# A change to a kernel

A Trainium2 kernel in raw Bass. Each change is traced through the code before it is run; then its result is given, and at the end why.

## The inputs

From the reference program:

~~~python
D_MODEL = 1024
BATCH = 1
SEQ = 512
DEPTH = 2
SWA_Q_HEADS = 8
SWA_KV_HEADS = 2
SWA_HEAD_DIM = 64
WINDOW = 128
ROT_DIM = SWA_HEAD_DIM // 4
ROPE_THETA = 500000.0
GDN_HEADS = 4
GDN_HEAD_DIM = 128
CONV_K = 4
GDN_CHUNK = 64
RET_HEADS = 4
RET_QK_DIM = 256
RET_V_DIM = 512
RET_CHUNK = 128
XPOS_THETA = 10000.0
N_GROUPS = 4
EXPERTS_PER_GROUP = 8
N_EXPERTS = N_GROUPS * EXPERTS_PER_GROUP
TOP_K = 2
D_EXPERT = 512
MOE_BLOCK = 128
EPS = 1e-6
SWA_Q_W = SWA_Q_HEADS * SWA_HEAD_DIM
SWA_KV_W = SWA_KV_HEADS * SWA_HEAD_DIM
GDN_W = GDN_HEADS * GDN_HEAD_DIM
EVEN_SPLITS = (SWA_Q_W, SWA_KV_W, SWA_KV_W, 3 * GDN_W, GDN_W, GDN_HEADS, GDN_HEADS)
EVEN_IN = SWA_Q_W + 2 * SWA_KV_W + 4 * GDN_W + 2 * GDN_HEADS
EVEN_MIX = SWA_Q_W + GDN_W
RET_QK_W = RET_HEADS * RET_QK_DIM
RET_V_W = RET_HEADS * RET_V_DIM
ODD_SPLITS = (RET_QK_W, RET_QK_W, RET_V_W, RET_V_W)
ODD_IN = 2 * RET_QK_W + 2 * RET_V_W
ODD_MIX = RET_V_W
kernel_name = 'hybrid_swa_gdn_retention_hmoe'
def setup_inputs(seed: int = 0) -> dict:
    key = jax.random.key(seed)
    ks = jax.random.split(key, 24)
    f32 = jnp.float32
    n_even = (DEPTH + 1) // 2
    n_odd = DEPTH // 2
    def normal(k, shape, scale):
        return jax.random.normal(k, shape, f32) * scale
    def gain(k, shape):
        return 1.0 + 0.02 * jax.random.normal(k, shape, f32)
    dt = jnp.exp(jax.random.uniform(ks[5], (n_even, GDN_HEADS), f32, np.log(1e-3), np.log(1e-1)))
    return {
        'x': normal(ks[0], (BATCH, SEQ, D_MODEL), 1.0),
        'ln_mix_even': gain(ks[1], (n_even, D_MODEL)),
        'w_in_even': normal(ks[2], (n_even, D_MODEL, EVEN_IN), D_MODEL ** -0.5),
        'conv_w_even': normal(ks[3], (n_even, CONV_K, 3 * GDN_W), CONV_K ** -0.5),
        'a_log_even': jnp.log(jax.random.uniform(ks[4], (n_even, GDN_HEADS), f32, 1.0, 16.0)),
        'dt_bias_even': dt + jnp.log(-jnp.expm1(-dt)),
        'q_gain_even': gain(ks[6], (n_even, SWA_HEAD_DIM)),
        'k_gain_even': gain(ks[7], (n_even, SWA_HEAD_DIM)),
        'sinks_even': normal(ks[8], (n_even, SWA_Q_HEADS), 1.0),
        'gdn_gain_even': gain(ks[9], (n_even, GDN_HEAD_DIM)),
        'w_out_even': normal(ks[10], (n_even, EVEN_MIX, D_MODEL), EVEN_MIX ** -0.5),
        'ln_mix_odd': gain(ks[11], (n_odd, D_MODEL)),
        'w_in_odd': normal(ks[12], (n_odd, D_MODEL, ODD_IN), D_MODEL ** -0.5),
        'w_out_odd': normal(ks[13], (n_odd, ODD_MIX, D_MODEL), ODD_MIX ** -0.5),
        'ln_ffn': gain(ks[14], (DEPTH, D_MODEL)),
        'w_router_group': normal(ks[15], (DEPTH, D_MODEL, N_GROUPS), D_MODEL ** -0.5),
        'b_router_group': normal(ks[16], (DEPTH, N_GROUPS), 0.01),
        'w_router_expert': normal(ks[17], (DEPTH, D_MODEL, N_EXPERTS), D_MODEL ** -0.5),
        'b_router_expert': normal(ks[18], (DEPTH, N_EXPERTS), 0.01),
        'w_gate': normal(ks[19], (DEPTH, N_EXPERTS, D_MODEL, D_EXPERT), D_MODEL ** -0.5),
        'w_up': normal(ks[20], (DEPTH, N_EXPERTS, D_MODEL, D_EXPERT), D_MODEL ** -0.5),
        'w_down': normal(ks[21], (DEPTH, N_EXPERTS, D_EXPERT, D_MODEL), D_EXPERT ** -0.5),
    }
def setup_inputs(seed=0):
    import zlib
    import numpy as np
    out = dict(_drawn_inputs(seed))
    spreads = {}
    factors = {'k_gain_even': 2.751}
    for name, (base, spread) in spreads.items():
        noise = np.random.default_rng([zlib.crc32(name.encode()), seed]).standard_normal(out[name].shape)
        drawn = base * np.exp(spread * noise) if base else spread * noise
        out[name] = jnp.asarray(drawn.astype(out[name].dtype))
    for name, factor in factors.items():
        out[name] = (out[name] * factor).astype(out[name].dtype)
    return out
~~~

## The kernel

This version passes the check below. Parts that the changes do not touch are left out, as marked.

~~~python
from contextlib import ExitStack
import numpy as np
import concourse.bass as bass
from concourse import mybir
F32 = mybir.dt.float32
F32R = mybir.dt.float32r
I32 = mybir.dt.int32
ALU = mybir.AluOpType
ACT = mybir.ActivationFunctionType
AX = mybir.AxisListType.X
P = 128
D = 1024
SEQ = 512
NT = SEQ // P
KT = D // P
EPS = 1e-6
BIG = 1e30
RING = 6
SLOT = 4096
# ... lines 20 to 24 left out
RH, RQ, RV = 4, 256, 512
NG, EPG, NE, DE = 4, 8, 32, 512
SLOTS = 64
NR = NG + NE
def constants():
    i = np.arange(P)
    same = (i[:, None] // CH) == (i[None, :] // CH)
    even = {
        "ident": np.eye(P),
        "ones": np.ones((P, P)),
        "before": i[:, None] < i[None, :],
        "cum": same & (i[:, None] <= i[None, :]),
        "chunk": same,
        "later": np.where(i[:, None] > i[None, :], BIG, 0.0),
    }
    r, c = i[:, None] % HB, np.arange(HB)[None, :]
    even["diag"] = r == c
    for lv in range(LEVELS - 1):
        b = 1 << lv
        even[f"level{lv}"] = (r // (2 * b) == c // (2 * b)) & ((r // b) % 2 == 1) & ((c // b) % 2 == 0)
    q, k = i[:, None], np.arange(2 * P)[None, :] - P
    even["window"] = np.where((q - k >= 0) & (q - k < P), 0.0, -BIG)
    half = ADH // 8
    inv = (np.float32(1.0) / np.float32(500000.0) ** (np.arange(half, dtype=np.float32) * np.float32(2.0) / np.float32(16))).astype(np.float32)
# ... lines 49 to 55 stand in the diff
    ang = (np.arange(SEQ, dtype=np.float32)[None, :] * freq[:, None]).astype(np.float32).astype(np.float64)
    odd["xcos"], odd["xsin"] = np.cos(ang), np.sin(ang)
    lg = np.log(1.0 - 2.0 ** (-5.0 - np.arange(RH)))
    kscale = RQ ** -0.5
    for h in range(RH):
        rel = np.arange(SEQ)[None, :] - i[:, None]
        odd[f"decay{h}"] = np.where(rel >= 0, np.exp(np.maximum(rel, 0) * lg[h]), 0.0) * kscale
    return even, odd
def columns(tables):
    at, n = {}, 0
    for name, a in tables.items():
        at[name] = (n, n + a.shape[1])
        n += a.shape[1]
    return at, n
def program(nc, x, ln_mix_even, w_in_even, conv_w_even, a_log_even, dt_bias_even, q_gain_even, k_gain_even,
# ... lines 71 to 78 left out
    with ctx:
        def sb(name, shape, dt=F32):
            return ctx.enter_context(nc.sbuf_tensor(name, shape, dt))
        def sem(name):
            return ctx.enter_context(nc.semaphore(name))
        def sb_twin(name, shape):
            at = -(-nc.sbuf_base // 32) * 32
# ... lines 86 to 88 left out
        X = sb("X", [P, NT, D])
# ... lines 90 to 94 left out
        rstd = sb("rstd", [P, NT])
        mhalf = sb("mhalf", [P, 64])
        WR = sb("WR", [P, KT, NR])
        br = sb("br", [P, NR])
# ... lines 99 to 102 left out
        AU, AU_r = sb_twin("AU", [P, 10 * P])
        PARAMS = 16 * 7
        PB = [ctx.enter_context(nc.psum_tensor(f"bank{i}", [P, 512], F32)) for i in range(8)]
        def const(name):
            a, b = ce[name]
            return CE[:, a:b]
        ident, ones = const("ident"), const("ones")
# ... lines 110 to 175 left out
        w_landed = [sem(f"w_landed{s}") for s in range(RING)]
        ident_in, consts_in, params_in, odd_in, router_in, gcol_in = (sem(s) for s in (
            "ident_in", "consts_in", "params_in", "odd_in", "router_in", "gcol_in"))
        gain_in = [sem(f"gain_in{i}") for i in range(2)]
        mhalf_set = sem("mhalf_set")
        turns = sem("turns")
        resid = sem("resid")
        ss_done, rstd_done, xn_done, tr_done, tr_out_a, tr_out_d = (sem(s) for s in (
            "ss_done", "rstd_done", "xn_done", "tr_done", "tr_out_a", "tr_out_d"))
        act_step, dve_step, pool_step = sem("act_step"), sem("dve_step"), sem("pool_step")
        S = {}
        def sg(name):
            if name not in S:
                S[name] = sem(name)
            return S[name]
        class Steps:
            def __init__(self, eng, s):
                self.eng, self.sem, self.n = eng, s, 0
# ... lines 194 to 201 stand in the diff
        def alone(eng):
            eng.sem_inc(turns, 1)
        R_EVEN, R_MOE0, R_ODD, R_MOE1 = 8, 12, 12 + 32, 12 + 32 + 4
        TR_OUT = (0, 16, 20, 36, 40)
        NORM_BANKS = {0: ((0, 1, 2, 3), (4, 5, 6, 7)), 2: ((6, 7, 4, 5), (6, 7, 4, 5))}
        def x_wait(eng, ph, t):
            if ph == 0:
                eng.wait_ge(sg(f"x_in{t}"), 16)
            else:
                eng.wait_ge(resid, [0, 2 * (t + 1), R_EVEN + t + 1, R_ODD - 8 + 2 * (t + 1)][ph])
# ... lines 212 to 221 left out
        def norm_act_out(act, ph, q):
            if q == 0:
                act.wait_ge(gain_in[ph // 2], 16)
                if ph:
                    act.wait_ge(*moe_wait(0, "y", NE))
            for k in range(KT):
                at, bank, gain = norm_at(ph, q, k)
                act.wait_ge(tr_done, 8 * ph + 4 * q + k // 2 + 1)
                act.activation((HTU if ph else HTU0)[at], bank, ACT.Copy, scale=gain).then_inc(tr_out_a, 1)
        def norm_pool(pool, ph, step, tiles=range(NT)):
            for t in tiles:
                if ph and t == 0:
                    pool.wait_ge(*((xn_done, NT), moe_wait(0, "routed", 1), (sg("r_zs"), NT * RH))[ph - 1])
                pool.wait_ge(ss_done, NT * ph + t + 1)
                step.then(pool.tensor_scalar(rstd[:, t:t + 1], sumsq[:, t:t + 1], 1.0 / D, EPS, ALU.mult, ALU.add))
                pool.tensor_tensor(rstd[:, t:t + 1], rstd[:, t:t + 1], mhalf[:, 0:1], ALU.pow).then_inc(rstd_done, 1)
        def gain_load(eng, i):
            eng.dma_start(gmix[:, i, :], gains[i][0].rearrange("(p k) -> p k", p=P)).then_inc(gain_in[i], 16)
        def norm_dve(dve, t):
            dve.wait_ge(rstd_done, t + 1)
            dve.tensor_scalar(XN[:, t, :], X[:, t, :], rstd[:, t:t + 1], None, ALU.mult).then_inc(xn_done, 1)
        def norm_dve_out(dve, ph, q, ks):
            for k in ks:
                at, bank, gain = norm_at(ph, q, k)
# ... lines 246 to 248 left out
                dve.scalar_tensor_tensor(HT_r[at], bank, gain, (HTU if ph else HTU0)[at].bitcast(F32), ALU.mult, ALU.subtract).then_inc(tr_out_d, 1)
        def norm_pe(pe, ph, tiles=range(NT)):
            for t in tiles:
# ... lines 252 to 258 left out
                for k in range(KT):
                    if ph and t == 0 and k % 2 == 0:
                        pe.wait_ge(*moe_wait(0, "added", 8 * (PAIRS - 1) + k // 2 + 1))
# ... lines 262 to 264 left out
        s_ = Carve(SCR, SCR_N)
# ... lines 266 to 299 left out
        def split_kvq_act(act, i):
            c, up, a = kvq_part(i)
            act.wait_ge(w_landed[c], landed(c))
            act.copy(up[:, a], slot_of(c)[:, a]).then_inc(sg("e_upper"), 1)
        def split_kvq_dve(dve, i):
            c, up, a = kvq_part(i)
            dve.wait_ge(sg("e_upper"), i + 1)
            dve.tensor_tensor(ring_r[:, c, a], slot_of(c)[:, a], up[:, a].bitcast(F32), ALU.subtract).then_inc(sg("kvq_lower"), 1)
        def gdn_part(a, n):
            return a.rearrange("p (k s n) -> p k s n", k=KT, s=4)[:, :, n % 4, :]
        def split_gdn_act(act, n):
# ... lines 311 to 319 left out
            act.copy(gdn_part(WU0, n), gdn_part(slot_of(c), n)).then_inc(sg("e_upper"), 1)
        def split_gdn_lower(eng, n):
# ... lines 322 to 324 left out
            eng.wait_ge(sg("e_upper"), E_GDN + n + 1)
            eng.tensor_tensor(gdn_part(ring_r[:, c % RING, :], n), gdn_part(slot_of(c), n), gdn_part(WU0, n).bitcast(F32), ALU.subtract).then_inc(sg("e_lower"), 1)
        def oute_part(i):
            return c_oute + i // 4, slice(i % 4 * SLOT // 4, (i % 4 + 1) * SLOT // 4)
        def split_oute_act(act, i):
# ... lines 330 to 332 left out
            act.copy(ring_r[:, 4 + i // 4, a], slot_of(c)[:, a]).then_inc(sg("e_upper"), 1)
        def attn_pe(pe):
# ... lines 335 to 352 left out
            pe.matmul(PB[1][:, 0:16], const("chunk"), g_val, start=True, stop=True).then_inc(sg("g_cum"), 1)
# ... lines 354 to 404 left out
        def attn_act(act, step):
            for n in range(8):
                t = n % 4
                act.wait_ge(sg("a_proj"), n + 1)
                if n < 4:
                    act.copy(A1[:, t, 512:776], PB[n][:, 0:264]).then_inc(sg("a_proj_out"), 1)
# ... lines 411 to 427 left out
            for t in range(NT):
                act.wait_ge(sg("a_qt"), t + 1)
                act.copy(qT[:, :, t * P:(t + 1) * P], PB[2 + t % 2][:, :].rearrange("p (j q) -> p j q", j=4)).then_inc(sg("a_qt_out"), 1)
            act.copy(kT, PB[6][:, :]).then_inc(sg("a_qt_out"), 1)
# ... lines 432 to 599 left out
        s_.n = mixed
        areas = dict(scr=s_, ht=Carve(HT[:, :, :].rearrange("p k n -> p (k n)"), KT * SEQ),
                     ring=Carve(ring[:, 2:4, :].rearrange("p a n -> p (a n)"), 2 * SLOT))
        def b512(first="scr"):
# ... lines 604 to 986 left out
        def products_dve(dve, h, step):
            H = heads[h]
            table = lambda name: const(name)[:, None, :].to_broadcast([P, NT, HB])
            step.wait()
# ... lines 991 to 995 left out
            step.wait()
            dve.tensor_tensor(H.Cc, H.Ec, table("level0"), ALU.mult).then_inc(sg("d_T"), 1)
            dve.wait_ge(sg("d_T"), nth(h, 0, LEVELS))
            dve.tensor_tensor(H.Tc, table("diag"), H.Cc, ALU.subtract).then_inc(sg("d_Tm"), 1)
# ... lines 1000 to 1009 left out
        def gdn_dve(dve, step):
            bc = lambda name, n=P: const(name)[:, None, :].to_broadcast([P, NT, n])
            sq4 = lambda bank, n=0: t4(bank[:, n * NT * HB:(n + 1) * NT * HB])
            def split_oute(i):
                c, a = oute_part(i)
                dve.wait_ge(sg("e_upper"), E_OUT + i + 1)
                dve.tensor_tensor(ring_r[:, c % RING, a], slot_of(c)[:, a], ring_r[:, 4 + i // 4, a].bitcast(F32), ALU.subtract).then_inc(sg("e_lower"), 1)
# ... lines 1017 to 1019 left out
            def later(h):
                H = heads[h]
                dve.wait_ge(*pair_stage("diff", h))
# ... lines 1023 to 1028 left out
            def rest(h):
# ... lines 1030 to 1042 left out
            def level_out(h, lv):
# ... lines 1044 to 1047 left out
                step.wait()
# ... lines 1049 to 1051 left out
                elif lv == LEVELS - 2:
                    step.then(dve.tensor_tensor(H.TTm[lo, :, lo], H.TTc[lo], b[lo], ALU.subtract))
                    dve.tensor_tensor(H.TTm[hi, :, hi], H.TTc[hi], b[hi], ALU.subtract).then_inc(sg("d_T"), 1)
                else:
                    dve.tensor_tensor(H.TTc, H.TTc if lv else bc("diag", HB), b, ALU.subtract).then_inc(sg("d_T"), 1)
                if 0 < lv < LEVELS - 1:
                    dve.wait_ge(sg("d_Tm"), nth(h, lv - 1, LEVELS - 1))
                    dve.tensor_tensor(H.Tc, H.Tc, sq4(H.B, 1), ALU.subtract).then_inc(sg("d_Tm"), 1)
            def step_out(h, n):
                H = heads[h]
                if n < NT - 1:
                    dve.wait_ge(sg("d_S"), nth(h, n, NT))
                    dve.wait_ge(sg("d_kv_new"), nth(h, n, NT - 1))
                    dve.scalar_tensor_tensor(H.St, H.St, H.eGB[:, n, P - 1:P], H.A[:, GD:2 * GD], ALU.mult, ALU.add).then_inc(sg("d_S"), 1)
            def gated(h):
# ... lines 1067 to 1070 left out
                step.wait()
# ... lines 1072 to 1127 left out
        def raw(l, t):
            a = raw_at[l] + t % 2 * 1024
            return SCR[:, a:a + 1024].rearrange("p (k n) -> p k n", k=KT)
# ... lines 1131 to 1153 left out
        def oute_dve(dve):
# ... lines 1155 to 1157 left out
            for n in range(8):
# ... lines 1159 to 1161 left out
                dve.tensor_tensor(xs, xs, out_bank(n)[:, :], ALU.add).then_inc(resid, 1)
# ... lines 1163 to 1165 left out
        def r32(a):
            return SCR_r[:, s_.n - a.shape[1]:s_.n]
        PAIRS = NE // 2
        s_.n, s_.size = 0, CO_AT
        tg = lambda a: a.rearrange("p (t n) -> p t n", t=NT)
        OH, OHG = tg(r32(s_(NT * P))), tg(s_(NT * P))
        XG, XTt = s_(D), s_(D).rearrange("p (k n) -> p k n", k=KT)
        SIL, HHT = s_(512), s_(512)
        YU, YL = r32(s_(D)), r32(s_(D))
        OTG = [s_(512) for _ in range(2)]
# ... lines 1176 to 1188 stand in the diff
        ROUTE = dict(m_route_pe=("logits0", "logits1", "logits2", "logits3", "counts"), m_route_dve=("gain", "gdiff", "ediff", "masks", "routed"))
        PER_LAYER = dict(rexp=2, xn_upper=NT, xn_lower=NT,
                         **dict.fromkeys(("oh", "ohg", "ot", "ot_out", "gs_out", "gate", "up", "sil", "hh", "ht", "ht_out"), PAIRS),
                         **dict.fromkeys(("gat", "xg", "xt", "xt_out", "y", "y_upper", "y_lower"), NE),
                         **dict.fromkeys(("comb", "added"), 8 * PAIRS))
        def route_of(name):
            return next((by for by, stages in ROUTE.items() if name in stages), None)
        def moe_sem(l, name):
            return sg(route_of(name) or (f"m_{name}" if name in PER_LAYER else f"m{l}_{name}"))
        OVER = dict(pe=("v_gat", "v_xt", "v_g0", "v_g1", "v_u0", "v_u1", "v_ht", "v_y0", "v_y1", "v_comb"),
                    act=("v_xg", "v_sil", "v_ht_out", "v_y_upper"),
                    dve=("v_ones", "v_oh", "v_xt_out", "v_hh", "v_y_lower", "v_added"))
        def over_done(l, name):
            return next(sg(f"m{l}_over_{eng}") for eng, stages in OVER.items() if name in stages)
        def over_wait(l, name, n):
            stages = next(x for x in OVER.values() if name in x)
            return over_done(l, name), n * len(stages) + stages.index(name) + 1
        def moe_wait(l, name, value):
# ... lines 1207 to 1217 stand in the diff
                pool.wait_ge(*moe_wait(0, "routed", 1))
            pool.dma_start(WR[:, :, 0:NG], k_rows(w_router_group[l], 0, NG)).then_inc(router_in, 16)
            pool.dma_start(WR[:, :, NG:NR], k_rows(w_router_expert[l], 0, NE)).then_inc(router_in, 16)
            pool.dma_start(br[:, 0:NG], b_router_group[l:l + 1, :].to_broadcast([P, NG])).then_inc(router_in, 16)
            pool.dma_start(br[:, NG:NR], b_router_expert[l:l + 1, :].to_broadcast([P, NE])).then_inc(router_in, 16)
        R_BANK = PB[6]
        def raw_bank(t, kk):
            return PB[2 * (t % 2) + kk]
        def raw_pe(pe, l, t):
            ph = 2 * l + 1
            x_wait(pe, ph, t)
            if t == 0:
                pe.wait_ge(*((sg("r_o_out"), NT * RH) if l else (resid, 2)))
            if t >= 2:
                pe.wait_ge(tr_out_a, TR_OUT[ph] + t - 1)
                pe.wait_ge(tr_out_d, TR_OUT[ph] + t - 1)
            for kk in range(2):
# ... lines 1235 to 1241 stand in the diff
                if l:
# ... lines 1243 to 1251 stand in the diff
            if n == 5:
                logits_pe(pe, l, 0)
            if n == 6:
                raw_pe(pe, l, 1)
            if n == 7:
# ... lines 1257 to 1264 stand in the diff
            eng.wait_ge(tr_done, 8 * ph + 2 * t + kk + 1)
            if t >= 2:
                eng.wait_ge(*moe_wait(l, f"logits{t - 2}", 1))
            return copy(raw(l, t)[:, 4 * kk:4 * kk + 4, :], raw_bank(t, kk)[:, :].rearrange("p (k q) -> p k q", k=4))
# ... lines 1269 to 1272 left out
        def router_act(act, l):
            ph = 2 * l + 1
            act.wait_ge(*((sg("r_tr"), NT * RH) if l else (sg("m_tr"), 8)))
            def upper(t):
                act.wait_ge(rstd_done, NT * ph + t + 1)
                act.activation(by_parity(XNU[:, t, :]), by_pairs(X[:, t, :]), ACT.Copy, scale=rstd[:, t:t + 1]).then_inc(moe_sem(l, "xn_upper"), 1)
            for t in range(NT):
# ... lines 1280 to 1282 left out
                raw_out(act, act.copy, l, t, 0).then_inc(tr_out_a, 1)
                if t >= 2:
                    upper(t)
        def router_gain(dve, l):
            dve.wait_ge(router_in, 64 * (l + 1))
            dve.wait_ge(gcol_in, 16)
            dve.tensor_tensor(WR[:, :, :], WR[:, :, :], gcol[:, l, :, None].to_broadcast([P, KT, NR]), ALU.mult).then_inc(moe_sem(l, "gain"), 1)
        def lower_dve(dve, l, t):
            dve.wait_ge(*moe_wait(l, "xn_upper", t + 1))
            dve.scalar_tensor_tensor(by_parity(XN_r[:, t, :]), by_pairs(X[:, t, :]), rstd[:, t:t + 1], by_parity(XNU[:, t, :].bitcast(F32)),
                                     ALU.mult, ALU.subtract).then_inc(moe_sem(l, "xn_lower"), 1)
# ... lines 1294 to 1301 left out
        def keep_clock(pe, n):
            for _ in range(n):
                pe.matmul(PB[7][:, :], ones, CE[:, 0:512], start=True, stop=True)
        def route_pe(pe, l):
# ... lines 1306 to 1320 stand in the diff
            act.activation(e2, m2, ACT.Exp).then_inc(ms("rexp"), 1)
        def route_dve(dve, l, step):
# ... lines 1323 to 1370 stand in the diff
        LAST_ORDER = (0, 2, 1, 4, 3, 6, 5, 7)
        def comb_bank(m):
            return BC[m % 2]
        def last_bank(n):
            return PB[(6, 7, 4, 5, 0, 1, 2, 3)[n]]
        BG, BU = BX
        def freed(l, q, n):
# ... lines 1378 to 1388 stand in the diff
            for j in range(4):
                mm = pe.transpose(BX[g][:, j * P:(j + 1) * P], XG[:, g * 512 + j:(g + 1) * 512:4], ident)
            return mm
        def xt_copy(dve, l, g):
            return dve.tensor_tensor(XTt[:, g:KT:2, :], BX[g][:, :].rearrange("p (k n) -> p k n", k=4),
                                     gcol[:, l, g:KT:2, None].to_broadcast([P, 4, P]), ALU.mult)
# ... lines 1395 to 1402 left out
        def x_tile(k, u):
            return XTt[:, k, u * SLOTS:(u + 1) * SLOTS]
# ... lines 1405 to 1447 left out
        def is_at(i, n):
            return isinstance(i, int) and i == n
        def experts_pe(pe, l):
            ms = lambda n: moe_sem(l, n)
            mw = lambda n, v: moe_wait(l, n, v)
            last = PAIRS - 1
            def gate(i):
# ... lines 1455 to 1457 left out
                hidden_mm(pe, BG, range(2), w_two(l, 0, KT)).then_inc(ms("gate"), 1)
# ... lines 1459 to 1467 left out
            def down(i):
                for u in range(2):
                    pe.wait_ge(*w_need(l, 4 + u, i))
                if not is_at(i, 0):
# ... lines 1472 to 1475 left out
            def combine(i, b, ms_):
                for m in ms_:
                    if m == 0:
                        pe.wait_ge(*mw("y_lower", 2 * i + 2))
                        pe.wait_ge(*mw("ot_out", i + 1))
                    if not (is_at(i, 0) and m < 2):
                        pe.wait_ge(*mw("added", 8 * i + m - 1))
# ... lines 1483 to 1494 stand in the diff
            def slots_transposed(i):
                if not is_at(i, 0):
                    pe.wait_ge(*mw("gs_out", i))
                pe.wait_ge(*mw("ohg", i + 1))
                ot_mm(pe).then_inc(ms("ot"), 1)
            def pair(i, b):
                gate(i)
                up(i)
                more = not is_at(i, last)
                before = not is_at(i, 0)
                if before:
# ... lines 1506 to 1536 left out
            pe.wait_ge(*mw("routed", 1))
            n_most = pe.value_load(cnt[0:1, 0:1], min_val=0, max_val=SEQ)
            with pe.If(n_most > SLOTS):
                with pe.Fori(1, SEQ // SLOTS) as b:
                    with pe.Fori(0, PAIRS) as i:
                        n = (b - 1) * PAIRS + i
                        def wait(name):
                            pe.wait_ge(*over_wait(l, name, n))
                            alone(pe)
# ... lines 1546 to 1548 left out
                        wait("v_oh")
# ... lines 1550 to 1552 left out
                        wait("v_xg")
# ... lines 1554 to 1556 left out
                        wait("v_xt_out")
# ... lines 1558 to 1560 left out
                        wait("v_hh")
                        ht_mm(pe).then_inc(over_done(l, "v_ht"), 1)
                        wait("v_ht_out")
# ... lines 1564 to 1568 left out
                        wait("v_y_lower")
# ... lines 1570 to 1572 left out
                        wait("v_added")
        def experts_act(act, l, step):
            ms = lambda n: moe_sem(l, n)
            mw = lambda n, v: moe_wait(l, n, v)
            last = PAIRS - 1
            def x_gathered(i, half):
                act.wait_ge(*mw("gat", 2 * i + half + 1))
                act.copy(XG[:, half * 512:(half + 1) * 512], BX[half][:, :]).then_inc(ms("xg"), 1)
# ... lines 1581 to 1593 left out
            def pair(i, b):
                more = not is_at(i, last)
                act.wait_ge(*mw("gate", i + 1))
# ... lines 1597 to 1600 left out
                act.copy(HHT, BH[:, :]).then_inc(ms("ht_out"), 1)
# ... lines 1602 to 1609 left out
            act.wait_ge(*mw("routed", 1))
            n_most = act.value_load(cnt[0:1, 0:1], min_val=0, max_val=SEQ)
            with act.If(n_most > SLOTS):
                with act.Fori(1, SEQ // SLOTS) as b:
                    with act.Fori(0, PAIRS) as i:
# ... lines 1615 to 1622 left out
                        act.copy(HHT, BH[:, :]).then_inc(over_done(l, "v_ht_out"), 1)
# ... lines 1624 to 1626 left out
        def experts_dve(dve, l, step):
            ms = lambda n: moe_sem(l, n)
            mw = lambda n, v: moe_wait(l, n, v)
            last = PAIRS - 1
            pair_slots = const("slot")[:, None, None, :].to_broadcast([P, NT, 2, SLOTS])
            by_pair = lambda a: a.rearrange("p t (u s) -> p t u s", u=2)
            def of_pair(a, i):
                cols = a[:, :, slice(2 * i, 2 * i + 2) if isinstance(i, int) else bass.ds(2 * i, 2)]
# ... lines 1635 to 1640 stand in the diff
                dve.wait_ge(*mw("xt", 2 * i + g + 1))
                xt_copy(dve, l, g).then_inc(ms("xt_out"), 1)
            def hidden(i, b):
                dve.wait_ge(*mw("sil", i + 1))
                dve.wait_ge(*mw("gs_out", i + 1))
                dve.wait_ge(*mw("up", i + 1))
                hidden_mul(dve, b).then_inc(ms("hh"), 1)
            def y_out(i):
                for half in range(2):
                    if l == 0 and is_at(i, last) and upto > 2 and half == 0:
# ... lines 1651 to 1653 left out
            def add(i, m):
# ... lines 1655 to 1657 left out
                dve.tensor_tensor(x_part(m), x_part(m), comb_bank(m)[:, :], ALU.add).then_inc(ms("added"), 1)
            def add_last(n, m):
                dve.wait_ge(*mw("comb", 8 * last + n + 1))
                dve.wait_ge(*mw("added", 8 * last + m - 7))
                dve.tensor_tensor(x_part(m), x_part(m), last_bank(n)[:, :], ALU.add).then_inc(ms("added"), 1)
# ... lines 1663 to 1666 left out
            def pair(i, b):
                more = not is_at(i, last)
                if more:
                    dve.wait_ge(*mw("gat", 2 * i + 2))
                    dve.wait_ge(*mw("ohg", i + 1))
                    one_hots(i + 1).then_inc(ms("oh"), 1)
                dve.wait_ge(*mw("gs_out", i + 1))
                ot_ones(dve, b).then_inc(ms("ot_out"), 1)
                if more:
                    dve.wait_ge(*mw("oh", i + 2))
                    dve.wait_ge(*mw("ot", i + 1))
                    gated(i + 1).then_inc(ms("ohg"), 1)
                hidden(i, b)
                adds(i - 1, range(6))
                if more:
                    x_out(i + 1, 0)
                adds(i - 1, (6, 7))
# ... lines 1684 to 1690 stand in the diff
            gated(0).then_inc(ms("ohg"), 1)
            x_out(0, 0)
            x_out(0, 1)
            pairs_loop(dve, pair)
            base = (R_EVEN, R_ODD)[l]
            n_most = dve.value_load(cnt[0:1, 0:1], min_val=0, max_val=SEQ)
            with dve.If(n_most < SLOTS + 1):
# ... lines 1698 to 1702 left out
            with dve.If(n_most > SLOTS):
# ... lines 1704 to 1706 left out
                with dve.Fori(1, SEQ // SLOTS) as b:
                    dve.tensor_scalar(POSM, POSM, -float(SLOTS), None, ALU.add).then_inc(ms("v_pos"), 1)
                    dve.wait_ge(ms("v_pos"), b)
                    alone(dve)
                    with dve.Fori(0, PAIRS) as i:
                        n = (b - 1) * PAIRS + i
                        one_hots(i).then_inc(over_done(l, "v_ones"), 1)
# ... lines 1714 to 1732 left out
        def experts_sp(sp, l):
            mats = (w_gate[l], w_up[l], w_down[l])
            def load(i, q):
                c = c_moe[l] + q
                sp.wait_ge(*(released[c - RING] if is_at(i, 0) else freed(l, q, i)))
# ... lines 1738 to 1744 left out
        def overflow_sp(sp, l):
            ms = lambda n: moe_sem(l, n)
            mw = lambda n, v: moe_wait(l, n, v)
            sp.wait_ge(*mw("routed", 1))
            n_most = sp.value_load(cnt[0:1, 0:1], min_val=0, max_val=SEQ)
            with sp.If(n_most > SLOTS):
                sp.wait_ge(*mw("y", NE))
# ... lines 1752 to 1762 left out
        s_.n = 0
        two = lambda a: a.rearrange("p (m n) -> p m n", m=2)
        QR, KR = (two(s_(1024)) for _ in range(2))
# ... lines 1766 to 1783 left out
        def split_act(act, j, qs=range(4)):
            c = odd_at[odd_order[j]][1]
            act.wait_ge(w_landed[c % RING], landed(c))
            if j < 2:
                act.wait_ge(*moe_wait(0, ("up", "y")[j], (PAIRS, NE)[j]))
            else:
                act.wait_ge(*left[j - 2])
            for q in qs:
                at = slice(q * SLOT // 4, (q + 1) * SLOT // 4)
                act.copy(WU[j % 2][:, at], slot_of(c)[:, at]).then_inc(sg("r_upper"), 1)
        def split_lower(eng, j, qs=range(4)):
            c = odd_at[odd_order[j]][1]
            for q in qs:
                at = slice(q * SLOT // 4, (q + 1) * SLOT // 4)
                eng.wait_ge(sg("r_upper"), 4 * j + q + 1)
                eng.tensor_tensor(ring_r[:, c % RING, at], slot_of(c)[:, at], WU[j % 2][:, at].bitcast(F32), ALU.subtract).then_inc(sg("r_lower"), 1)
# ... lines 1800 to 1931 left out
        def ret_act(act, step):
            act.wait_ge(odd_in, 16)
            at = lambda name, h: odd_at[name, h][0]
            act.wait_ge(rstd_done, NT * 3)
            def z_out(h, t):
                act.wait_ge(sg("r_z"), NT * h + t + 1)
                act.activation(ZS[:, t, :], PB[4 + t % 2][:, :], ACT.Silu, scale=rstd[:, t:t + 1]).then_inc(sg("r_zs"), 1)
# ... lines 1939 to 1965 left out
        def ret_pool(pool, step):
            at = lambda name, h: odd_at[name, h][0]
# ... lines 1968 to 1976 left out
        def ret_dve(dve, step):
# ... lines 1978 to 1995 left out
            both = ((0, QR), (1, KR))
# ... lines 1997 to 2067 left out
        def _(sp):
# ... lines 2069 to 2111 left out
        def _(pool):
# ... lines 2113 to 2147 left out
        def _(act):
# ... lines 2149 to 2171 left out
        def _(dve):
# ... lines 2173 to 2195 left out
        def _(pe):
# ... lines 2197 to 2210 left out
    return np.ascontiguousarray(np.concatenate([np.asarray(a, np.float32) for a in tables.values()], axis=1))
# ... lines 2212 to 2225 left out
~~~

## The check

Each version is built for the chip and then run in the instruction-level simulator with its race detector on. The run must end, and the outputs must be finite and agree with the reference within bounds. A version can fail by a data race, a semaphore race, a deadlock, NaN or inf, wrong values, a read of memory that it has not written, or a refusal by the build. The simulator fills memory that was never written with NaN and refuses most reads of bytes that still belong to an earlier tile.

## Change 1, to the kernel above

~~~diff
--- before.py
+++ after.py
@@ -49,7 +49,7 @@
     ang = (np.arange(SEQ, dtype=np.float32)[:, None] * inv[None, :]).astype(np.float32)
     ang = ang.reshape(NT, P, half).transpose(1, 0, 2).reshape(P, NT * half).astype(np.float64)
     even["rcos"], even["rsin"] = np.cos(ang), np.sin(ang)
-    even["slot"] = np.broadcast_to(np.arange(SLOTS), (P, SLOTS))
+    even["slot"] = np.broadcast_to(1 + np.arange(SLOTS), (P, SLOTS))
     even["first"] = np.broadcast_to(16 - np.arange(EPG), (P, EPG))
     odd = {}
     freq = (np.float32(1.0) / np.float32(10000.0) ** np.linspace(0.0, 1.0, RQ // 2, dtype=np.float32)).astype(np.float32)
@@ -194,8 +194,9 @@
             def __call__(self, ins):
                 ins.then_inc(self.sem, 1)
                 self.n += 1
-            def wait(self):
-                self.eng.wait_ge(self.sem, self.n)
+                return self.n
+            def wait(self, n=None):
+                self.eng.wait_ge(self.sem, self.n if n is None else n)
             def then(self, ins):
                 self(ins)
                 self.wait()
@@ -1176,13 +1177,12 @@
         OT = [SCR_r[:, s_.n - 1024 + 512 * b:s_.n - 512 + 512 * b] for b in range(2)]
         GSL = s_(2)
         XNU = HT_r[:, :, :].rearrange("p k n -> p (k n)").rearrange("p (t n) -> p t n", t=NT)
-        LG = tg(s_(NT * NR))
-        dg, eg, selg, ohg = (tg(s_(16)) for _ in range(4))
-        EL4 = s_(NT * 32).rearrange("p (t e g) -> p t e g", t=NT, g=NG)
-        EL, EL2, dd, oh1, oh2 = (tg(s_(NT * EPG)) for _ in range(5))
-        gmax, vmax, m1, m2, e2, gate1, gate2, rsg = (s_(NT) for _ in range(8))
-        M1, M2, POSM, GG = (tg(s_(NT * NE)) for _ in range(4))
-        MMz = s_((NT + 1) * NE)
+        LG = tg(AU[:, 0:NT * NR])
+        before_r, ones_r = (AU_r[:, NT * NR + n * P:NT * NR + (n + 1) * P] for n in range(2))
+        dg, eg, ohg, m1g, m2g, v1g, v2g, gap, go1, go2 = (tg(s_(16)) for _ in range(10))
+        gmax, vmax, m2, e2, gate1, gate2, rsg = (s_(NT) for _ in range(7))
+        M1, M2, MG, POSM, GG = (tg(s_(NT * NE)) for _ in range(5))
+        MMz = r32(s_((NT + 1) * NE))
         MM = tg(MMz[:, 0:NT * NE])
         cnt_f = s_(1)
         cnt = sb("cnt", [P, 1], I32)
@@ -1207,11 +1207,6 @@
             if by := route_of(name):
                 return sg(by), l * len(ROUTE[by]) + ROUTE[by].index(name) + value
             return moe_sem(l, name), value + l * PER_LAYER.get(name, 0)
-        def one_hot(dve, step, out_oh, diff):
-            n = out_oh.shape[2]
-            step.then(dve.scalar_tensor_tensor(out_oh, diff, 0.0, const("first")[:, None, 0:n].to_broadcast([P, NT, n]), ALU.is_equal, ALU.mult))
-            step.then(dve.tensor_reduce(vmax, out_oh, AX, ALU.max))
-            step.then(dve.tensor_tensor(out_oh, out_oh, vmax[:, :, None].to_broadcast([P, NT, n]), ALU.is_equal))
         def route_pool(pool, l):
             if l:
                 pool.wait_ge(*moe_wait(0, "logits3", 1))
@@ -1235,7 +1230,7 @@
                 for j in range(4):
                     mm = pe.transpose(raw_bank(t, kk)[:, j * P:(j + 1) * P], X[:, t, 4 * kk + j:D:KT], ident)
                 mm.then_inc(tr_done, 1)
-        def logits_pe(pe, l, t):
+        def logits_pe(pe, l, t, ks=range(KT)):
             ph = 2 * l + 1
             if t == 0:
                 pe.wait_ge(*moe_wait(l, "gain", 1))
@@ -1243,9 +1238,10 @@
                     pe.wait_ge(sg("r_ytl"), NT * RH)
             pe.wait_ge(tr_out_a, TR_OUT[ph] + t + 1)
             pe.wait_ge(tr_out_d, TR_OUT[ph] + t + 1)
-            for k in range(KT):
+            for k in ks:
                 mm = pe.matmul(R_BANK[:, t * NR:(t + 1) * NR], raw(l, t)[:, k, :], WR[:, k, :], start=(k == 0), stop=(k == KT - 1))
-            mm.then_inc(moe_sem(l, f"logits{t}"), 1)
+            if KT - 1 in ks:
+                mm.then_inc(moe_sem(l, f"logits{t}"), 1)
         def router_pe(pe, l, n):
             if n == 4:
                 raw_pe(pe, l, 0)
@@ -1257,8 +1253,10 @@
                 raw_pe(pe, l, 2)
                 logits_pe(pe, l, 1)
             if n == 8:
-                logits_pe(pe, l, 2)
+                logits_pe(pe, l, 2, range(4))
                 raw_pe(pe, l, 3)
+                logits_pe(pe, l, 2, range(4, KT))
+                keep_clock(pe, 1)
                 logits_pe(pe, l, 3)
         def raw_out(eng, copy, l, t, kk):
             ph = 2 * l + 1
@@ -1306,15 +1304,19 @@
             ms = lambda n: moe_sem(l, n)
             mw = lambda n, v: moe_wait(l, n, v)
             keep_clock(pe, 4)
+            pe.wait_ge(*mw("tables", 1))
             pe.wait_ge(*mw("masks", 1))
-            pe.matmul(PB[5][:, 0:(NT + 1) * NE], const("before"), MMz, start=True, stop=False)
+            pe.matmul(PB[5][:, 0:(NT + 1) * NE], before_r, MMz, start=True, stop=False)
             for u in range(NT):
-                mm = pe.matmul(PB[5][:, (u + 1) * NE:(NT + 1) * NE], ones, MM[:, u:u + 1, :].to_broadcast([P, NT - u, NE]), start=False, stop=(u == NT - 1))
+                mm = pe.matmul(PB[5][:, (u + 1) * NE:(NT + 1) * NE], ones_r, MM[:, u:u + 1, :].to_broadcast([P, NT - u, NE]), start=False, stop=(u == NT - 1))
             mm.then_inc(ms("counts"), 1)
             keep_clock(pe, 1)
         def route_act(act, l):
             ms = lambda n: moe_sem(l, n)
             mw = lambda n, v: moe_wait(l, n, v)
+            act.wait_ge(*mw("logits0", 1))
+            act.copy(before_r, const("before"))
+            act.copy(ones_r, ones).then_inc(ms("tables"), 1)
             act.wait_ge(*mw("gdiff", 1))
             act.activation(eg, dg, ACT.Exp).then_inc(ms("rexp"), 1)
             act.wait_ge(*mw("ediff", 1))
@@ -1323,48 +1325,73 @@
             ms = lambda n: moe_sem(l, n)
             mw = lambda n, v: moe_wait(l, n, v)
             bt = lambda a, n: a[:, :, None].to_broadcast([P, NT, n])
-            dve.wait_ge(*mw("logits3", 1))
-            dve.wait_ge(rstd_done, NT * (2 * l + 2))
-            step.then(dve.tensor_tensor(LG, tg(R_BANK[:, 0:NT * NR]), bt(rstd[:, :], NR), ALU.mult))
-            step.then(dve.tensor_tensor(LG, LG, br[:, None, :].to_broadcast([P, NT, NR]), ALU.add))
-            step.then(dve.tensor_reduce(gmax, LG[:, :, 0:NG], AX, ALU.max))
-            dve.tensor_tensor(dg, LG[:, :, 0:NG], bt(gmax, NG), ALU.subtract).then_inc(ms("gdiff"), 1)
+            by_group = lambda a: a.rearrange("p t (g e) -> p t g e", g=NG)
+            per_group = lambda a: a[:, :, :, None].to_broadcast([P, NT, NG, EPG])
+            first_of = const("first")[:, None, None, :].to_broadcast([P, NT, NG, EPG])
+            lg, le = LG[:, :, 0:NG], by_group(LG[:, :, NG:NR])
+            oh1, oh2, both, gaps, rest = (by_group(a) for a in (M1, M2, MG, POSM, GG))
+            for t in range(NT):
+                dve.wait_ge(*mw(f"logits{t}", 1))
+                dve.wait_ge(rstd_done, NT * (2 * l + 1) + t + 1)
+                step(dve.scalar_tensor_tensor(LG[:, t, :], R_BANK[:, t * NR:(t + 1) * NR], rstd[:, t:t + 1], br[:, :], ALU.mult, ALU.add))
+            step.wait()
+            group = step(dve.tensor_reduce(gmax, lg, AX, ALU.max))
+            expert = step(dve.tensor_reduce(m1g, le, AX, ALU.max))
+            step.wait(group)
+            dve.tensor_tensor(dg, lg, bt(gmax, NG), ALU.subtract).then_inc(ms("gdiff"), 1)
+            step.wait(expert)
+            expert = step(dve.tensor_tensor(gaps, le, per_group(m1g), ALU.subtract))
             dve.wait_ge(*mw("gdiff", 1))
-            one_hot(dve, step, ohg, dg)
-            step.then(dve.tensor_tensor(EL4, LG[:, :, NG:NR].rearrange("p t (g e) -> p t e g", g=NG),
-                                        ohg[:, :, None, :].to_broadcast([P, NT, EPG, NG]), ALU.mult))
-            step.then(dve.tensor_reduce(EL, EL4, AX, ALU.add))
-            step.then(dve.tensor_reduce(m1, EL, AX, ALU.max))
-            step.then(dve.tensor_tensor(dd, EL, bt(m1, EPG), ALU.subtract))
-            one_hot(dve, step, oh1, dd)
-            step.then(dve.scalar_tensor_tensor(EL2, oh1, -BIG, EL, ALU.mult, ALU.add))
-            step.then(dve.tensor_reduce(m2, EL2, AX, ALU.max))
-            step.then(dve.tensor_tensor(dd, EL2, bt(m2, EPG), ALU.subtract))
-            one_hot(dve, step, oh2, dd)
-            dve.tensor_tensor(m2, m2, m1, ALU.subtract).then_inc(ms("ediff"), 1)
-            for M, oh in ((M1, oh1), (M2, oh2)):
-                step(dve.tensor_tensor(M.rearrange("p t (g e) -> p t g e", g=NG), ohg[:, :, :, None].to_broadcast([P, NT, NG, EPG]),
-                                       oh[:, :, None, :].to_broadcast([P, NT, NG, EPG]), ALU.mult))
-            step(dve.memset(MMz[:, NT * NE:(NT + 1) * NE], 0.0))
-            step.wait()
-            dve.tensor_tensor(MM, M1, M2, ALU.add).then_inc(ms("masks"), 1)
-            dve.wait_ge(*mw("counts", 1))
-            dve.wait_ge(*mw("masks", 1))
-            step.then(dve.scalar_tensor_tensor(POSM, tg(PB[5][:, 0:NT * NE]), 1.0, MM, ALU.add, ALU.mult))
-            step.then(dve.tensor_scalar(POSM, POSM, -1.0, None, ALU.add))
-        def gates_dve(dve, l, step):
-            ms = lambda n: moe_sem(l, n)
-            mw = lambda n, v: moe_wait(l, n, v)
-            bt = lambda a: a[:, :, None].to_broadcast([P, NT, NE])
+            group = step(dve.scalar_tensor_tensor(ohg, dg, 0.0, const("first")[:, None, 0:NG].to_broadcast([P, NT, NG]), ALU.is_equal, ALU.mult))
+            step.wait(expert)
+            expert = step(dve.scalar_tensor_tensor(oh1, gaps, 0.0, first_of, ALU.is_equal, ALU.mult))
+            step.wait(group)
+            group = step(dve.tensor_reduce(vmax, ohg, AX, ALU.max))
+            step.wait(expert)
+            expert = step(dve.tensor_reduce(v1g, oh1, AX, ALU.max))
+            step.wait(group)
+            group = step(dve.tensor_tensor(ohg, ohg, bt(vmax, NG), ALU.is_equal))
+            step.wait(expert)
+            expert = step(dve.tensor_tensor(oh1, oh1, per_group(v1g), ALU.is_equal))
+            step(dve.tensor_scalar(MMz[:, NT * NE:(NT + 1) * NE], ones[:, 0:NE], 0.0, None, ALU.mult))
+            step.wait(expert)
+            step.then(dve.scalar_tensor_tensor(rest, oh1, -BIG, le, ALU.mult, ALU.add))
+            step.then(dve.tensor_reduce(m2g, rest, AX, ALU.max))
+            expert = step(dve.tensor_tensor(gaps, rest, per_group(m2g), ALU.subtract))
+            gate = step(dve.tensor_tensor(gap, m2g, m1g, ALU.subtract))
+            step.wait(expert)
+            expert = step(dve.scalar_tensor_tensor(oh2, gaps, 0.0, first_of, ALU.is_equal, ALU.mult))
+            step.wait(gate)
+            gate = step(dve.tensor_tensor(gap, gap, ohg, ALU.mult))
+            step.wait(expert)
+            expert = step(dve.tensor_reduce(v2g, oh2, AX, ALU.max))
+            step.wait(gate)
+            dve.tensor_reduce(m2, gap, AX, ALU.add).then_inc(ms("ediff"), 1)
+            step.wait(expert)
+            step.then(dve.tensor_tensor(oh2, oh2, per_group(v2g), ALU.is_equal))
+            step.then(dve.tensor_tensor(MG, M1, M2, ALU.add))
+            dve.tensor_tensor(by_group(MM), both, per_group(ohg), ALU.mult).then_inc(ms("masks"), 1)
             dve.wait_ge(*mw("rexp", 2))
             step.then(dve.tensor_reduce(rsg, eg, AX, ALU.add))
             step.then(dve.scalar_tensor_tensor(gate1, e2, 1.0, rsg, ALU.add, ALU.mult))
             step.then(dve.reciprocal(gate1, gate1))
+            dve.wait_ge(*mw("counts", 1))
+            dve.wait_ge(*mw("masks", 1))
+            step.then(dve.scalar_tensor_tensor(POSM, tg(PB[5][:, 0:NT * NE]), 1.0, MM.bitcast(F32), ALU.add, ALU.mult))
+        def gates_dve(dve, l, step):
+            ms = lambda n: moe_sem(l, n)
+            mw = lambda n, v: moe_wait(l, n, v)
+            bt = lambda a: a[:, :, None].to_broadcast([P, NT, NG])
+            by_group = lambda a: a.rearrange("p t (g e) -> p t g e", g=NG)
+            per_group = lambda a: a[:, :, :, None].to_broadcast([P, NT, NG, EPG])
+            step(dve.tensor_reduce(cnt_f, PB[5][:, NT * NE:(NT + 1) * NE], AX, ALU.max))
+            step(dve.tensor_tensor(go1, ohg, bt(gate1), ALU.mult))
+            step.wait()
             step.then(dve.tensor_tensor(gate2, gate1, e2, ALU.mult))
-            step(dve.tensor_tensor(M1, M1, bt(gate1), ALU.mult))
-            step.then(dve.tensor_tensor(M2, M2, bt(gate2), ALU.mult))
+            step(dve.tensor_tensor(by_group(M1), by_group(M1), per_group(go1), ALU.mult))
+            step.then(dve.tensor_tensor(go2, ohg, bt(gate2), ALU.mult))
+            step.then(dve.tensor_tensor(by_group(M2), by_group(M2), per_group(go2), ALU.mult))
             step(dve.tensor_tensor(GG, M1, M2, ALU.add))
-            step.then(dve.tensor_reduce(cnt_f, PB[5][:, NT * NE:(NT + 1) * NE], AX, ALU.max))
             dve.tensor_copy(cnt[:, :], cnt_f).then_inc(ms("routed"), 1)
             dve.wait_ge(*mw("routed", 1))
         BX, BH, BOT, BY, BC = PB[0:2], PB[2], PB[3], PB[4:6], PB[6:8]
@@ -1378,11 +1405,12 @@
             return moe_wait(l, ("gate", "up", "y")[q // 2], n if q < 4 else 2 * n)
         def one(e):
             return slice(e, e + 1) if isinstance(e, int) else bass.ds(e, 1)
-        def gather_mm(pe, half, lower_ready=None):
+        def gather_mm(pe, half, ready=()):
             for i, part in enumerate((XNU, XN_r)):
                 for t in range(NT):
-                    if i and not t and lower_ready:
-                        pe.wait_ge(*lower_ready)
+                    for at, sem_value in ready:
+                        if at == (i, t):
+                            pe.wait_ge(*sem_value)
                     mm = pe.matmul(BX[half][:, :], OH[:, t, :], part[:, t, half * 512:(half + 1) * 512], start=(t + i == 0), stop=(t == NT - 1 and i == 1))
             return mm
         def xt_mm(pe, g):
@@ -1483,12 +1511,15 @@
                     comb_mm(pe, comb_bank(m), m, b).then_inc(ms("comb"), 1)
             def gather(i, half):
                 if half == 0:
-                    pe.wait_ge(*mw("oh", i + 1))
                     if is_at(i, 0):
+                        pe.wait_ge(*mw("oh_first", 1))
                         pe.wait_ge(*mw("xn_upper", NT))
+                    else:
+                        pe.wait_ge(*mw("oh", i + 1))
                 if not is_at(i, 0):
                     pe.wait_ge(*mw(("sil", "hh")[half], i))
-                gather_mm(pe, half, mw("xn_lower", NT) if is_at(i, 0) and half == 0 else None).then_inc(ms("gat"), 1)
+                ready = (((0, 2), mw("oh", 1)), ((1, 0), mw("xn_lower", NT - 1)), ((1, NT - 1), mw("xn_lower", NT)))
+                gather_mm(pe, half, ready if is_at(i, 0) and half == 0 else ()).then_inc(ms("gat"), 1)
             def x_transposed(i, g):
                 pe.wait_ge(*mw("xg", 2 * i + g + 1))
                 xt_mm(pe, g).then_inc(ms("xt"), 1)
@@ -1635,6 +1666,10 @@
                 return cols[:, :, :, None].to_broadcast([P, NT, 2, SLOTS])
             def one_hots(i):
                 return dve.tensor_tensor(by_pair(OH), pair_slots, of_pair(POSM, i), ALU.is_equal)
+            def one_hots_first(ts):
+                n = ts.stop - ts.start
+                return dve.tensor_tensor(OH[:, ts, :].rearrange("p t (u s) -> p t u s", u=2), const("slot")[:, None, None, :].to_broadcast([P, n, 2, SLOTS]),
+                                         POSM[:, ts, 0:2, None].to_broadcast([P, n, 2, SLOTS]), ALU.is_equal)
             def gated(i):
                 return dve.tensor_tensor(by_pair(OHG), by_pair(OH).bitcast(F32), of_pair(GG, i), ALU.mult)
             def x_out(i, g):
@@ -1684,7 +1719,8 @@
                 if more:
                     x_out(i + 1, 1)
                 y_out(i)
-            one_hots(0).then_inc(ms("oh"), 1)
+            one_hots_first(slice(0, 2)).then_inc(ms("oh_first"), 1)
+            one_hots_first(slice(2, NT)).then_inc(ms("oh"), 1)
             lower_dve(dve, l, NT - 1)
             gates_dve(dve, l, step)
             dve.wait_ge(*mw("oh", 1))
~~~

### Trace

1. The hunks, in order.
   - `even["slot"]` becomes 1..64.
   - `Steps.__call__` returns its count, and `wait` takes an optional count.
   - LG moves to `AU[:, 0:144]`. `before_r` and `ones_r` are AU_r columns 144:272 and 272:400. The small scratch tiles are recarved and MMz becomes F32R.
   - `one_hot` is removed.
   - `logits_pe` takes `ks`. At n == 8, tile 2's logits are split around `raw_pe(3)`, and one `keep_clock` on PB[7] is added.
   - `route_pe` uses the rounded tables and waits on `tables`. `route_act` writes them.
   - `route_dve` and `gates_dve` are rewritten. They use R_BANK (PB[6]), PB[5], M1, M2, MG, POSM and GG.
   - `gather_mm` takes a list of waits. `oh_first` is new, and pair 0's one-hots are written in two halves.

2. Sizes. NT*NR = 4*36 = 144, and 144+128+128 = 400 of AU's 10*128 = 1280 columns. The old small scratch is 144+64+128+160+32+512+160+1 = 1201 columns. The new is 160+28+640+160+1 = 989. Scratch shrinks and nothing grows in SBUF.

3. Semaphores. `tables` and `oh_first` are in neither ROUTE nor PER_LAYER, so each gets a name per layer, four new ones in all, and `mw(...,1)` waits for 1. The total cannot be formed, because many allocations are left out.

4. Does the slot renumbering keep its meaning? The old POSM was (pos+1)*MM-1, compared with 0..63. The new one is (pos+1)*MM, compared with 1..64. An unrouted token now holds 0 and matches no slot. In the overflow loop `POSM - SLOTS` gives -64 for it, and pos 64 becomes 65-64 = 1, the first slot. The numbering agrees.

5. Are the F32R operands legal and written? `act.copy(before_r, const("before"))` and `act.copy(ones_r, ones).then_inc(ms("tables"), 1)` write both tables under the F32R name, and PE waits for `tables`. ScalarE is strict FIFO by the Trainium skill's TensorE page, and the second copy carries the increment. MM is written by `tensor_tensor(by_group(MM), ...)` and columns 128:160 by `tensor_scalar(... ones ... 0.0)`, both through MMz. The step count covers that zero write: the `step.then` on `rest` waits for everything before it, well ahead of `masks`. All values are 0 or 1, so rounding loses nothing. DVE reads back `MM.bitcast(F32)`.

6. Who else holds AU when ACT and DVE write it? Both writes follow `logits0`. In layer 0 the PE has issued, and in order finished, all matmuls ahead of logits0. AU's users are in left-out lines. A user in the output projection of later tiles would collide, but no printed line shows one.

7. The n == 8 order. `logits_pe(2, range(4))` starts PB[6] columns 72:108. `raw_pe(3)` transposes into PB[2] and PB[3]. k = 4..7 then continue with start=False. No start touches PB[6] in between, so the bits stay set. The increment comes only with k = 7, so the `logits2` index is unchanged. `raw_pe(3)` waits for copies of tile 1 and for the residual, neither of which needs the second half of logits2. No cycle arises. `keep_clock` writes PB[7] after `raw_pe(3)`, whose `x_wait` needs resid 2*4 = 8 in layer 0 and R_ODD = 44 in layer 1, so all residual adds that read projection banks are done.

8. The early logits reads. DVE waits `logits{t}` and reads `R_BANK[:, t*NR:(t+1)*NR]`. For t = 2 it reads columns 72:108 of PB[6] while PE may write 108:144 of the same bank for logits3. Does anything order these? No printed wait does: logits3 waits on tr_out_a and tr_out_d, which precede `route_dve`. The old code waited for `logits3`. The Trainium skill's PSUM page says PE writing and DVE reading one bank and quadrant in the same cycle raises an error, even at disjoint columns. The bytes differ, the values cannot change, and logits3's start clears bits, not data. Whether the detector reports this by bank or only by bytes is not settled here, so it stays open as the main risk.

9. `rstd_done`: for t = 3 the wait is 4*(2l+1)+4 = 4*(2l+2), the old value. For t = 0 it is one past the previous phase, which is that tile's rstd.

10. The two interleaved chains. `step.wait(group)` with later expert increments pending is sound only if DVE increments arrive in issue order; the TensorE page gives DVE as strict FIFO.
    - `dg` waits for gmax. `gaps` waits for m1g, and `oh1` for gaps. v1g and the equality follow under `expert`.
    - `rest` waits for all, then m2g waits. `gaps` is rewritten after oh1's read has finished. `gap` is multiplied by the finished `ohg`.
    - m2 waits for `gate` and signals ediff. MG waits for oh2, and MM for MG.
    - The order gdiff, ediff, masks, routed matches ROUTE.

    Every read has a wait covering its writer.

11. Shapes. `le` has free strides 36, 8, 1 over (4,4,8); `per_group` has 4, 1, 0; `first_of` has 0, 0, 1. Each has three free dims, and two merge in every operand. At most one tensor input is in PSUM in each DVE instruction.

12. Values. oh1 and oh2 are per-group winners. MM multiplies their sum by ohg, giving the old M1+M2. gap*ohg summed over groups is m2-m1 of the chosen group. GG = M1*go1 + M2*go2 is zero outside that group, as before.

13. gates_dve. `cnt_f` and go1 are both waited for. M1 is covered by go2's `then`, and M2 has its own. `step(GG)` is followed only by `tensor_copy(cnt)` carrying `routed`. Can `gated(0)` read GG early? It follows `wait_ge(routed)` for a later DVE instruction, which completes after GG in the FIFO. That wait closes it.

14. Gather for pair 0. PE waits `oh_first` before OH tiles 0 and 1, `oh` = 1 at (0,2), xn_lower NT-1 at (1,0) and NT at (1,3). `lower_dve(NT-1)` follows the one-hots and needs nothing from the gather. Later pairs still wait `oh`, i+1. Covered and free of a cycle.

15. `route_act` waits logits0, and `tables` needs nothing from that layer's `route_dve`. `rexp` 2 needs ediff, which precedes that wait on DVE. PE's counts need masks, issued before it. No deadlock.

16. Weighing. Values, waits and operands hold. The riskiest access is the DVE read of PB[6] for tile t during PE's logits of tile t+1. `dve.wait_ge(*mw(f"logits{t}", 1))` orders the bytes actually read, but not the bank, so a bank conflict is the leading alternative. Behind it stands an unseen late user of AU. The forecast is a pass with moderate confidence.

Verdict before the run: it passes the check (chance of passing: 62 in 100).

### Result

The version was refused by the build.

~~~text
AssertionError: scalar_tensor_tensor: in1 lowers to [[1608, 128], [0, 4], [0, 4], [1, 8]], which has 3 free dimensions of more than one element; the compiler back end takes at most two besides the partition dimension (contiguous dimensions merge: slice or rearrange the operand so that they do, or issue one scalar_tensor_tensor per outer index) (the compiler back end: "ScalarTensorTensor instruction requires 2D or 3D inputs")
  line 2259, in kernel: program(nc, *args)
  line 2207, in program: @block.vector
  line 2225, in _: route_dve(dve, l, step)
  line 1347, in route_dve: expert = step(dve.scalar_tensor_tensor(oh1, gaps, 0.0, first_of, ALU.is_equal, ALU.mult))
~~~

## Trying a fix

The build refuses in1 of `scalar_tensor_tensor` at line 1347: `first_of` lowers to [0, 4], [0, 4], [1, 8], three free dimensions where two are allowed. The `oh2` call repeats it. `M1`, `M2` and `POSM` are contiguous, so 4*4 = 16 rows of 8 leave one broadcast dimension. With only that mended, the build ran out of semaphores at `r_ytl`: `tables` and `oh_first` are in neither `ROUTE` nor `PER_LAYER`, so two layers create four. A repair has to supply both signals on semaphores that exist. ACT writes the tables before both `rexp` increments, so they become count 1 of three per layer. DVE signals `oh_first` between `masks` and `routed`, so it fits there in `m_route_dve`; `moe_wait` recomputes the counts from the tuple.

~~~diff
--- before.py
+++ after.py
@@ -1187,6 +1187,6 @@
         cnt_f = s_(1)
         cnt = sb("cnt", [P, 1], I32)
-        ROUTE = dict(m_route_pe=("logits0", "logits1", "logits2", "logits3", "counts"), m_route_dve=("gain", "gdiff", "ediff", "masks", "routed"))
-        PER_LAYER = dict(rexp=2, xn_upper=NT, xn_lower=NT,
+        ROUTE = dict(m_route_pe=("logits0", "logits1", "logits2", "logits3", "counts"), m_route_dve=("gain", "gdiff", "ediff", "masks", "oh_first", "routed"))
+        PER_LAYER = dict(rexp=3, xn_upper=NT, xn_lower=NT,
                          **dict.fromkeys(("oh", "ohg", "ot", "ot_out", "gs_out", "gate", "up", "sil", "hh", "ht", "ht_out"), PAIRS),
                          **dict.fromkeys(("gat", "xg", "xt", "xt_out", "y", "y_upper", "y_lower"), NE),
@@ -1305,5 +1305,5 @@
             mw = lambda n, v: moe_wait(l, n, v)
             keep_clock(pe, 4)
-            pe.wait_ge(*mw("tables", 1))
+            pe.wait_ge(*mw("rexp", 1))
             pe.wait_ge(*mw("masks", 1))
             pe.matmul(PB[5][:, 0:(NT + 1) * NE], before_r, MMz, start=True, stop=False)
@@ -1317,5 +1317,5 @@
             act.wait_ge(*mw("logits0", 1))
             act.copy(before_r, const("before"))
-            act.copy(ones_r, ones).then_inc(ms("tables"), 1)
+            act.copy(ones_r, ones).then_inc(ms("rexp"), 1)
             act.wait_ge(*mw("gdiff", 1))
             act.activation(eg, dg, ACT.Exp).then_inc(ms("rexp"), 1)
@@ -1328,5 +1328,6 @@
             by_group = lambda a: a.rearrange("p t (g e) -> p t g e", g=NG)
             per_group = lambda a: a[:, :, :, None].to_broadcast([P, NT, NG, EPG])
-            first_of = const("first")[:, None, None, :].to_broadcast([P, NT, NG, EPG])
+            by_row = lambda a: a.rearrange("p t n -> p (t n)").rearrange("p (c e) -> p c e", e=EPG)
+            first_of = const("first")[:, None, :].to_broadcast([P, NT * NG, EPG])
             lg, le = LG[:, :, 0:NG], by_group(LG[:, :, NG:NR])
             oh1, oh2, both, gaps, rest = (by_group(a) for a in (M1, M2, MG, POSM, GG))
@@ -1345,5 +1346,5 @@
             group = step(dve.scalar_tensor_tensor(ohg, dg, 0.0, const("first")[:, None, 0:NG].to_broadcast([P, NT, NG]), ALU.is_equal, ALU.mult))
             step.wait(expert)
-            expert = step(dve.scalar_tensor_tensor(oh1, gaps, 0.0, first_of, ALU.is_equal, ALU.mult))
+            expert = step(dve.scalar_tensor_tensor(by_row(M1), by_row(POSM), 0.0, first_of, ALU.is_equal, ALU.mult))
             step.wait(group)
             group = step(dve.tensor_reduce(vmax, ohg, AX, ALU.max))
@@ -1361,5 +1362,5 @@
             gate = step(dve.tensor_tensor(gap, m2g, m1g, ALU.subtract))
             step.wait(expert)
-            expert = step(dve.scalar_tensor_tensor(oh2, gaps, 0.0, first_of, ALU.is_equal, ALU.mult))
+            expert = step(dve.scalar_tensor_tensor(by_row(M2), by_row(POSM), 0.0, first_of, ALU.is_equal, ALU.mult))
             step.wait(gate)
             gate = step(dve.tensor_tensor(gap, gap, ohg, ALU.mult))
@@ -1372,5 +1373,5 @@
             step.then(dve.tensor_tensor(MG, M1, M2, ALU.add))
             dve.tensor_tensor(by_group(MM), both, per_group(ohg), ALU.mult).then_inc(ms("masks"), 1)
-            dve.wait_ge(*mw("rexp", 2))
+            dve.wait_ge(*mw("rexp", 3))
             step.then(dve.tensor_reduce(rsg, eg, AX, ALU.add))
             step.then(dve.scalar_tensor_tensor(gate1, e2, 1.0, rsg, ALU.add, ALU.mult))
~~~

Both calls keep two free dimensions, and no semaphore is added to those of the passing kernel. DVE waits for `rexp` 3, PE for 1, and the later increments of each shared semaphore come from the same engine in order. The new risk is a left-out line that counts on `rexp` or `m_route_dve` directly. The early reads of `R_BANK` and an unseen user of `AU` remain open. A pass is somewhat more likely than not. Chance of passing: 68 in 100.

The patched version failed with a data race.

~~~text
PsumBankConflict: PSUM bank conflict (core 0): DVE READ(bank6) and the earlier PE WRITE(bank6) both use PSUM bank 6, partitions 0-31, and nothing orders them: the earlier instruction is PE instruction #1819 and engine DVE is only synchronized with PE instructions through #1815. Two engines may not access one 2048-byte PSUM bank within the same 32-partition quadrant at the same time, reads included and whether or not their bytes overlap (here partitions 0-127 on PE and 0-127 on DVE): the bank is one single-ported RAM per partition and the hardware does not arbitrate. On trn2 the NEFF runs to completion and NRT reports TRAINIUM_NC_ERROR_TYPE_PSUM_COLLISION (NRT_EXEC_COMPLETED_WITH_ERR, code 1004), a colliding read can return corrupted data and a colliding Activation or DVE write is mostly dropped; measured for every pairing of a PE write, an Activation read or write and a DVE read or write in one block, clean across quadrants and across banks. Order the two with a semaphore wait, or put them on different banks. (neuron-cc's scheduler fences such pairs, in a pass concourse does not run;
~~~

### A second try, on top of the first

The run shows that the two build faults are gone, and that another one they hid now shows. DVE reads bank 6, which PE instruction #1819 writes on the same partitions, and DVE is synchronized with PE only through #1815. Bank 6 is `R_BANK`. Change 1 replaced the wait for `logits3` by `dve.wait_ge(*mw(f"logits{t}", 1))`, so DVE reads tile t's 36 columns while PE may write those of a later tile. The columns are disjoint, but the bank and quadrants are shared, and step 8 left exactly this open. A repair can order the reads after all logits matmuls. Waiting for `logits3` before the loop does so; separate banks would need room among banks used by `raw_bank`, `keep_clock` and the counts. The message is cut at its end.

~~~diff
--- before.py
+++ after.py
@@ -1332,6 +1332,6 @@
             lg, le = LG[:, :, 0:NG], by_group(LG[:, :, NG:NR])
             oh1, oh2, both, gaps, rest = (by_group(a) for a in (M1, M2, MG, POSM, GG))
+            dve.wait_ge(*mw("logits3", 1))
             for t in range(NT):
-                dve.wait_ge(*mw(f"logits{t}", 1))
                 dve.wait_ge(rstd_done, NT * (2 * l + 1) + t + 1)
                 step(dve.scalar_tensor_tensor(LG[:, t, :], R_BANK[:, t * NR:(t + 1) * NR], rstd[:, t:t + 1], br[:, :], ALU.mult, ALU.add))
~~~

After `logits3` PE's next printed writes go to PB[7] and PB[5], so nothing touches bank 6 during DVE's four reads. The logits need nothing from `route_dve`, so the wait closes no cycle, and no count changes. The fused scaling and bias, the interleaved chains, the rounded tables and the split one-hots remain. Still open are the untested waits after this read and a left-out user of `AU`, which makes a pass likely but not certain. Chance of passing: 77 in 100.

The patched version passed the check.

The run confirms that the build takes the version and that waiting for `logits3` removes the bank conflict; the patched version was not run on a chip. No printed run shows the semaphore shortage or tests that hunk alone. This cures the fault but gives up reading earlier tiles beside later logits. `raw_bank` uses banks 0 to 3, `keep_clock` 7, counts 5, so PB[4] for tile 3 is another place, if left-out lines leave it free; the reads of tiles 0 to 2, which share bank 6, would then still have to wait for `logits2`.

## Why change 1 failed

By the message, `scalar_tensor_tensor` takes at most two free dimensions of more than one element once contiguous ones have merged. The removed `one_hot` broadcast one axis only, to `[P, NT, n]`, and so stayed at two.

The second rule is the bank message's: two engines may not use one PSUM bank in one quadrant unordered, even at disjoint bytes. The old single wait for `logits3` had kept DVE's reads behind all the logits matmuls.

On a chip. The build refuses this version, so no program exists and nothing reaches a chip.

The trace in hindsight. Step 11 went wrong: "Each has three free dims, and two merge in every operand." It set down `first_of` as 0, 0, 1 and assumed that two zero-step dimensions merge, without asking what the builder does with broadcasts or what `scalar_tensor_tensor` in particular takes.

Step 8 named the read of PB[6] beside logits3 and left open whether the detector goes by bank or by bytes; the run of the first try shows that it goes by bank. Its "the values cannot change" is too strong for a chip: the PSUM page says that colliding reads mostly return wrong data, at disjoint columns too. The forecast of a pass should have weighed that page more, since the old wait was in the removed lines.

Step 16 carries the error of step 11 on when it says that the operands hold.

To carry over. When a `scalar_tensor_tensor` gains a grouped or broadcast axis, write out each operand's lowered steps and counts and allow two free dimensions of more than one element, counted after contiguous ones have merged. Two adjacent broadcast dimensions of step 0 stayed separate here, so merge the rows by rearranging first. When a wait for the last of several matmuls is split per tile, ask whether their outputs share a PSUM bank and quadrant: disjoint columns are not enough.
